# A change to a kernel

A Trainium2 kernel in Tile. Each change is traced through the code before it is run; then its result is given, and at the end why.

## The inputs

From the reference program:

~~~python
D_MODEL = 1024
BATCH = 1
SEQ = 256
DEPTH = 1
GRID_W = 64
CTX_LEN = 256
MLA_HEADS = 8
MLA_NOPE = 64
MLA_ROPE = 32
MLA_QK = MLA_NOPE + MLA_ROPE
MLA_V = 64
Q_LORA = 384
KV_LORA = 256
NA_HEADS = 8
NA_DIM = 64
NA_WIN_H = 8
NA_WIN_W = 16
MIX_WIDTH = MLA_HEADS * MLA_V + NA_HEADS * NA_DIM
Q_COLS = Q_LORA + NA_HEADS * NA_DIM
KV_COLS = KV_LORA + MLA_ROPE + 2 * NA_HEADS * NA_DIM
N_GROUPS = 4
EXPERTS_PER_GROUP = 4
N_EXPERTS = N_GROUPS * EXPERTS_PER_GROUP
TOP_K_IN_GROUP = 2
D_EXPERT = 512
Q_BLOCK = 128
ROPE_THETA = 10000.0
NORM_EPS = 1e-6
MASK_VALUE = -1e30
CHUNK = 64
MEM_LEN = 256
CONV_DIM = D_MODEL
CONV_WIDTH = 3
SB_HEADS = 16
SB_HEAD_DIM = 64
SB_DIM = SB_HEADS * SB_HEAD_DIM
SB_BLOCK = 128
X_HEADS = 4
X_HEAD_DIM = 256
X_DIM = X_HEADS * X_HEAD_DIM
N_BRANCH = 3
D_FF = 4 * D_MODEL
EPS = 1e-6
IN_SPLITS = [CONV_DIM, CONV_DIM, CONV_DIM, SB_DIM, SB_DIM, SB_DIM, X_DIM, N_BRANCH * D_MODEL]
IN_COLS = int(sum(IN_SPLITS))
_drawn_inputs = setup_inputs
def setup_inputs(seed=0):
    out = dict(first_inputs(seed))
    for name, value in second_inputs(seed + 1).items():
        if name != "x":
            out[name + "_2"] = value
    return out
def setup_inputs(seed=0):
    import zlib
    import numpy as np
    out = dict(_drawn_inputs(seed))
    spreads = {}
    factors = {'norm_attn_g': 8.0,
     'norm_ffn_g': 4.568,
     'q_a_norm_g': 8.0,
     'kv_a_norm_g': 8.0,
     'na_rel_bias': 4.199,
     'b_router_group': 7.813,
     'b_router_expert': 8.0,
     'g_mix_2': 2.999,
     'g_mem_2': 8.0,
     'q_norm_g_2': 8.0,
     'k_norm_g_2': 8.0,
     'g_mlp_2': 13.015}
    for name, (base, spread) in spreads.items():
        noise = np.random.default_rng([zlib.crc32(name.encode()), seed]).standard_normal(out[name].shape)
        drawn = base * np.exp(spread * noise) if base else spread * noise
        out[name] = __import__('jax').numpy.asarray(drawn.astype(out[name].dtype))
    for name, factor in factors.items():
        out[name] = (out[name] * factor).astype(out[name].dtype)
    return out
~~~

## The kernel

This version passes the check below. Parts that the changes do not touch are left out, as marked.

~~~python
from collections import deque
from contextlib import ExitStack
import numpy as np
import concourse.bass as bass
import concourse.tile as tile
from concourse import mybir
F32 = mybir.dt.float32
F32R = mybir.dt.float32r
BF = mybir.dt.bfloat16
I32 = mybir.dt.int32
AF = mybir.ActivationFunctionType
OP = mybir.AluOpType
AX = mybir.AxisListType
NS = 24
EPS = 1e-6
NEG = -1e30
CAP = 64
NE = 16
_PK = [("c", 8), ("c_ctx", 8), ("norm_attn_g", 8), ("norm_ffn_g", 8), ("q_a_norm_g", 3), ("kv_a_norm_g", 2),
       ("g_mix_2", 8), ("g_mem_2", 8), ("q_norm_g_2", 2), ("k_norm_g_2", 2), ("g_mlp_2", 8), ("conv_w_2", 24),
       ("final_norm_g", 8)]
PKC = {}
_n = 0
for _name, _r in _PK:
    PKC[_name] = (_n, _r)
    _n += _r
NPK = _n
C_ID, C_U, C_COS, C_SIN, C_NAM, C_IOTA, C_LT = 0, 128, 256, 288, 320, 384, 448
NC_ = 464
def host_consts():
    c = np.zeros((128, NC_), np.float32)
    p = np.arange(128)
    c[:, C_ID:C_ID + 128] = np.eye(128)
    c[:, C_U:C_U + 128] = p[:, None] < p[None, :]
    inv = (np.float32(10000.0) ** (-np.arange(0, 16, 2, dtype=np.float32) / np.float32(16))).astype(np.float32)
    for t in range(2):
        pos = p + 128 * t
        ang = np.concatenate([(pos // 64).astype(np.float32)[:, None] * inv,
                              (pos % 64).astype(np.float32)[:, None] * inv], axis=1).astype(np.float32)
        c[:, C_COS + 16 * t:C_COS + 16 * t + 16] = np.cos(ang)
        c[:, C_SIN + 16 * t:C_SIN + 16 * t + 16] = np.sin(ang)
    col = np.arange(64)
    st = np.clip(col - 8, 0, 48)
    ok = (col[None, :] >= st[:, None]) & (col[None, :] < st[:, None] + 16)
    c[:, C_NAM:C_NAM + 64] = np.where(np.concatenate([ok, ok])[:, ::-1], np.float32(0), np.float32(NEG))
    c[:, C_IOTA:C_IOTA + 64] = np.arange(64) - 1000
    c[:, C_LT:C_LT + 16] = (np.arange(4)[None, :] < np.arange(4)[:, None]).reshape(-1)
    return c
def prep(inp):
    f = {k: np.asarray(v) for k, v in inp.items()}
    a = {}
    a["consts"] = host_consts()
    a["pk"] = np.ascontiguousarray(np.concatenate([f[n].reshape(r, 128) for n, r in _PK]))
    f4 = f["norm_ffn_g"].reshape(2, 128, 4).transpose(0, 2, 1)
    a["pk"][PKC["norm_ffn_g"][0]:PKC["norm_ffn_g"][0] + 8] = f4.reshape(8, 128)
    rb = f["na_rel_bias"][0]
    pad = np.zeros((8, 15, 128), rb.dtype)
    pad[:, :, 48:79] = rb[:, :, ::-1]
    a["relpad"] = pad
    a["wr"] = np.ascontiguousarray(np.concatenate([f["w_router_group"][0], f["w_router_expert"][0]], axis=1))
    a["br"] = np.ascontiguousarray(np.concatenate([f["b_router_group"], f["b_router_expert"]], axis=1))
    a["bmod"] = np.ascontiguousarray(f["b_mod"].reshape(12, 512)[[0, 6, 4, 1, 7, 5, 2, 8, 10, 3, 9, 11]].reshape(4, 3, 512))
    a["fng"] = np.ascontiguousarray(f["final_norm_g"].reshape(1, 1024))
    a["x"], a["ctx"], a["mem"] = f["x"][0], f["ctx"][0], f["mem_2"][0]
    for n in ["w_mod", "w_in", "w_uq", "w_ukv", "w_out", "w_gate", "w_up", "w_down", "w_in_2", "w_conv_out_2",
              "w_sb_out_2", "w_mem_kv_2", "w_x_out_2", "w_out_2", "w_up_2", "w_down_2"]:
# ... lines 67 to 75 stand in the diff
    es = ExitStack()
    cp = es.enter_context(tc.tile_pool(name="cst", bufs=1))
    sp = es.enter_context(tc.tile_pool(name="slots", bufs=1))
    pp = es.enter_context(tc.tile_pool(name="ps", bufs=4, space=bass.MemoryType.PSUM))
    dp = es.enter_context(tc.tile_pool(name="dram", bufs=1, space=bass.MemoryType.DRAM))
    es.enter_context(tc.manual_schedule())
    free = deque(range(NS))
    owner = {}
    uid = [0]
    def take(shape, dt=F32, name="t"):
        assert free, ("no slot for", name, [o[1].name if hasattr(o[1], "name") else o[2] for o in owner.values()])
        i = free.popleft()
        uid[0] += 1
        t = sp.tile(shape, dt, name=f"{name}_{uid[0]}", tag=f"s{i}")
        owner[id(t)] = (i, t, name)
        return t
    def give(*ts):
        for t in ts:
            free.append(owner.pop(id(t))[0])
    def bank(tag="b"):
        uid[0] += 1
        return pp.tile([128, 512], F32, name=f"{tag}_{uid[0]}", tag=tag)
    plan = deque()
    loaded = {}
    lim = [99, 0]
    def pump():
        while plan and len(loaded) < lim[0] and len(free) > lim[1]:
            load_next()
    def keep(n):
        lim[:] = [99, n]
        pump()
    def load_next():
        key, shape, src = plan.popleft()
        t = take(shape, F32, "raw")
        loaded[key] = t
        if callable(src):
            src(t)
        else:
            nc.sync.dma_start(t, src)
    def raw(key):
        while key not in loaded:
            assert plan, key
            load_next()
        return loaded[key]
    def raw_done(key):
        give(loaded.pop(key))
    def kpn(ap):
        return ap.rearrange("(k p) n -> p k n", p=128)
    def runs(ap, r):
        return ap.rearrange("(p r) n -> p (r n)", r=r)
    def flat(t):
        return t.rearrange("p k n -> p (k n)")
    def plan_w(key, w, K, c0, n, r0=0):
        ps = []
        k = 0
        nk = K // 128
        while k < nk:
            m = min(4, nk - k)
            kk = (key, k)
            plan.append((kk, [128, m, n], kpn(w[r0 + k * 128:r0 + (k + m) * 128, c0:c0 + n])))
            ps.append((kk, m))
            k += m
        return ps
    la = [2]
    flip = [0]
    class Stream:
        def __init__(self):
            self.g = []
            self.prepared = {}
            self.pos = 0
            self.nprep = 0
            self.hold = None
        def add(self, job):
            k = 0
            tot = sum(m for _, m in job.pieces)
            for key, m in job.pieces:
                a = 0
                while a < m:
                    kg = min(2, m - a)
                    self.g.append((job, key, a, k, kg, k == 0, k + kg == tot, a + kg == m))
                    a += kg
                    k += kg
            job.end = len(self.g)
        def prep(self, i):
            job, key, a, k, kg, first, last, done = self.g[i]
            r = raw(key)
            s = take([128, 2, kg, job.n], F32R, "split")
            src = r[:, a:a + kg, :]
            flip[0] += 1
            if flip[0] % 4 == 0:
                V.tensor_copy(s[:, 0], src)
            else:
                A.activation(s[:, 0], src, AF.Copy)
            V.tensor_tensor(s[:, 1], src, s[:, 0].bitcast(F32), op=OP.subtract)
            if done:
                raw_done(key)
                pump()
            self.prepared[i] = s
        def step(self):
            i = self.pos
            end = len(self.g) if self.hold is None else self.hold
            while self.nprep <= min(i + la[0], end - 1):
                self.prep(self.nprep)
# ... lines 179 to 185 stand in the diff
                self.pos += 1
                return
            if first:
                job.accs = job.acc() if job.acc else [bank("acc")[:, :job.n] for _ in job.lhs]
            for m, (hi, lo) in enumerate(job.lhs):
                for kk in range(kg):
                    for j, (x, w) in enumerate(((hi, 0), (lo, 0), (hi, 1))):
                        T.matmul(job.accs[m], x(k + kk), s[:, w, kk, :],
                                 start=job.start and first and kk == 0 and j == 0,
                                 stop=job.stop and last and kk == kg - 1 and j == 2)
                if last and job.evac:
                    job.evac(m, job.accs[m])
            give(s)
# ... lines 199 to 208 stand in the diff
                    o = 256 * (b % per if ns == 1 else r)
                    for kk in range(kg):
                        for j, (x, w) in enumerate(((hi, 0), (lo, 0), (hi, 1))):
                            T.matmul(bk[:, o:o + 256], s[:, w, kk, 128 * b:128 * b + 128], x(k + kk),
                                     start=first and b % per == 0 and r == 0 and kk == 0 and j == 0,
                                     stop=last and kk == kg - 1 and j == 2, skip_group_check=True)
                if last and (b + 1) % per == 0:
                    job.evac(b // per, bk)
        def ahead(self, n):
            while self.nprep < min(self.pos + n, len(self.g)):
                self.prep(self.nprep)
                self.nprep += 1
        def run(self, job=None):
            end = job.end if job else len(self.g)
            while self.pos < end:
                self.step()
        def gen(self, job=None):
            end = job.end if job else len(self.g)
            while self.pos < end:
                self.step()
                yield
    S = Stream()
    def lhs_of(hi, lo, toks):
        return [((lambda k, t=t: hi[:, k, t:t + 128]), (lambda k, t=t: lo[:, k, t:t + 128])) for t in toks]
    def interleave(main, *others):
        acc = [0.0] * len(others)
        live = [True] * len(others)
        for _ in main:
            for i, (g, r) in enumerate(others):
                acc[i] += r
                while live[i] and acc[i] >= 1:
                    acc[i] -= 1
                    live[i] = next(g, StopIteration) is not StopIteration
        for i, (g, r) in enumerate(others):
            if live[i]:
                for _ in g:
                    pass
    def interleave_n(main, side, r):
        acc = 0.0
        for _ in main:
            acc += r
            while acc >= 1:
                acc -= 1
                next(side)
    def pipeline(n, stages, lags):
        mx = max(lags)
        for t in range(n + mx):
            for s, lag in zip(stages, lags):
                if 0 <= t - lag < n:
                    s(t - lag)
            yield
    ndbg = [0]
    def dump(name, ap):
        if dbg is not None and name in dbg:
            nc.sync.dma_start(dbg[name], ap)
    cst = cp.tile([128, NC_], F32, name="cst")
    pkr = cp.tile([NPK, 128], F32, name="pkr")
    mem = take([128, 2, 1024], F32, "mem")
    nc.sync.dma_start(mem, d["mem"].rearrange("(t p) d -> p t d", p=128))
    nc.sync.dma_start(cst, d["consts"])
    nc.sync.dma_start(pkr, d["pk"])
    ident = cst[:, C_ID:C_ID + 128]
    Um = cst[:, C_U:C_U + 128]
    A.preload_act_table_set("natural_log_exp_and_others")
    br = cp.tile([128, 20], F32, name="br")
    wr = cp.tile([128, 8, 20], F32, name="wr")
    P_memk = [plan_w(("mk", 0), d["w_mem_kv_2"], 1024, 0, 512)]
    xs, ctxs = [None], [None]
    def ld_x(t):
        nc.sync.dma_start(t, d["x"].rearrange("(t p) d -> p t d", p=128))
        nc.sync.dma_start(br, bass.AP(tensor=d["br"].tensor, offset=d["br"].offset, ap=[[0, 128], [1, 20]]))
        for h in range(2):
            nc.sync.dma_start(flat(wr[:, 4 * h:4 * h + 4]), runs(d["wr"][512 * h:512 * h + 512, :], 4))
    plan.append(("x", [128, 2, 1024], ld_x))
    P_memk += [plan_w(("mk", 1), d["w_mem_kv_2"], 1024, 512, 512)]
    plan.append(("ctx", [128, 2, 1024], d["ctx"].rearrange("(t p) d -> p t d", p=128)))
    def ld_bm(t):
        G.memset(t, 0.0)
        nc.sync.dma_start(t[0:128:32], d["bmod"])
        nc.sync.dma_start(t[1:128:32, 0, :], d["bmod"][:, 0, :])
# ... lines 289 to 297 left out
    mvq = [plan.pop() for _ in range(4)][::-1]
# ... lines 299 to 360 left out
    P_up, P_dn = [], []
    def plan_up(j):
        P_up.append(plan_w(("up", j), d["w_up_2"], 1024, 512 * j, 512))
# ... lines 364 to 376 left out
    b = bank()
    T.transpose(b[:, 0:NPK], pkr, cst[0:NPK, C_ID:C_ID + NPK])
    V.tensor_copy(cols, b[:, 0:NPK])
    def col(name, i=0, n=None):
        o, r = PKC[name]
        n = r - i if n is None else n
        return cols[:, o + i:o + i + n]
# ... lines 384 to 386 left out
    V.tensor_scalar(onesr, Um, 0.0, 1.0, op0=OP.mult, op1=OP.add)
# ... lines 388 to 392 left out
    V.tensor_scalar(maskb, negL.bitcast(F32), 1e30, None, op0=OP.mult)
    def smal(shape, name, dt=F32, bufs=1):
        return cp.tile(shape, dt, name=name, tag=name, bufs=bufs)
    def rstd_of(ss, D, name, bias=None):
# ... lines 397 to 400 left out
        if bias is None:
# ... lines 402 to 407 left out
        A.activation(r, t, AF.Exp, scale=-0.5)
        V.tensor_tensor(t, r, r, op=OP.mult)
        V.tensor_tensor(t, t, v, op=OP.mult)
        V.tensor_scalar(t, t, -0.5, 1.5, op0=OP.mult, op1=OP.add)
        V.tensor_tensor(r, r, t, op=OP.mult)
        return r
    def sumsq(acc, src):
        A.activation(junk[0][:, :src.shape[-1]], src, AF.Square, accum_out=acc)
    def trans_bank(srcs):
        bk = bank()
        for i, s in enumerate(srcs):
            p, m = s.shape[0], s.shape[1]
            T.transpose(bk[0:m, i * 128:i * 128 + p], s, ident)
        return bk
    def transposed_pairs(src, nk):
        for kp in range(nk // 2):
            bk = trans_bank([src(tt, 2 * kp + kk) for kk in range(2) for tt in range(2)])
            yield 2 * kp, bk.rearrange("p (k t) -> p k t", k=2)
    def hilo(hi, lo, src, gain=None):
        if gain is None:
            A.activation(hi, src, AF.Copy)
            V.tensor_tensor(lo, src, hi.bitcast(F32), op=OP.subtract)
        else:
            A.activation(hi, src, AF.Copy if isinstance(gain, float) else AF.Identity, scale=gain)
            V.scalar_tensor_tensor(lo, src, gain, hi.bitcast(F32), op0=OP.mult, op1=OP.subtract)
    ssm = smal([128, 2], "ssm")
    def mem_T(src, hi, lo):
        for k0, bk in transposed_pairs(lambda tt, k: src[:, tt, k * 128:(k + 1) * 128], 8):
            for kk in range(2):
                hilo(hi[:, k0 + kk], lo[:, k0 + kk], bk[:, kk], col("g_mem_2", k0 + kk, 1))
# ... lines 438 to 457 left out
    def memk_T(c):
        for k0, bk in transposed_pairs(lambda tt, k: ktmp[:, tt, 512 * c + k * 128:512 * c + k * 128 + 128], 4):
            for kk in range(2):
                A.activation(mkT[:, 4 * c + k0 + kk], bk[:, kk], AF.Identity, scale=col("k_norm_g_2", kk, 1))
# ... lines 462 to 467 left out
    J_mk = [Job(P_memk[c], 512, mlhs, ev_memk(c)) for c in range(2)]
    J_mv = [Job(P_memv[c], 512, mlhs, ev_memv(c)) for c in range(2)]
# ... lines 470 to 473 left out
    for i, _ in enumerate(mem_T(mem, memTh, memTl)):
# ... lines 475 to 486 left out
    A.activation(e16, cc, AF.Exp, scale=-1.0)
    V.tensor_scalar(e16, e16, 1.0, None, op0=OP.add)
    V.reciprocal(e16, e16)
    V.tensor_tensor(e16, e16, cc, op=OP.mult)
# ... lines 491 to 505 left out
    def mod_rows(Tn, ks=range(8)):
        for k in ks:
            if k == 0:
                modacc[Tn] = bank()
            w = raw(("mod", Tn, k))
            for g in range(4):
                T.matmul(modacc[Tn][32 * g:32 * g + 32, :], cond[:, k, :],
                         w[:, g // 2, 512 * (g % 2):512 * (g % 2) + 512] if Tn == 2 else w[:, g, :],
                         start=(k == 0), stop=(k == 7), skip_group_check=True)
# ... lines 515 to 522 left out
        bk = trans_bank([bm[:, Tn, j::4] if Tn else bm[:, Tn, j * 128:(j + 1) * 128] for j in range(4)])
# ... lines 524 to 548 left out
    for _ in mr:
# ... lines 550 to 556 left out
    for r in range(2):
        V.scalar_tensor_tensor(a1[:, r], modc[:, r, 2:4].rearrange("p g j -> p (g j)"), 1.0, col("norm_attn_g"),
# ... lines 559 to 567 left out
    def mod_T():
        for kp in range(4):
            for r, nm, src in ((1, "c", ctxt), (0, "x", xn)):
                bk = trans_bank([src[:, tt, (2 * kp + kk) * 128:(2 * kp + kk + 1) * 128]
                                 for kk in range(2) for tt in range(2)]).rearrange("p (k t) -> p k t", k=2)
                mt = md[:, nmd[0] % 4]
                nmd[0] += 1
                for kk in range(2):
                    k = 2 * kp + kk
                    A.activation(mt[:, kk], bk[:, kk], AF.Identity, scale=a1[:, r, k:k + 1], bias=sh1[r][:, k:k + 1])
                hi, lo = hT[nm]
                V.tensor_copy(hi[:, 2 * kp:2 * kp + 2], mt)
                V.tensor_tensor(lo[:, 2 * kp:2 * kp + 2], mt, hi[:, 2 * kp:2 * kp + 2].bitcast(F32), op=OP.subtract)
# ... lines 581 to 588 left out
    def ev_kvl(m, ps):
        A.activation(st["kvl"][:, m, :], ps, AF.Copy)
        sumsq(sskv[:, m:m + 1], ps[:, 0:256])
    def ev_ql(m, ps):
        A.activation(st["ql"][:, m, :], ps, AF.Copy)
        sumsq(ssq[:, m:m + 1], ps)
    def ev_nq(i, ps):
        A.activation(st["nqT"][:, 2 * i:2 * i + 2].rearrange("p a t -> p (a t)"), ps, AF.Copy, scale=0.125)
    def ev_nk(i, ps):
        if i % 2:
            V.tensor_copy(st["nkT"][:, i], ps)
        else:
            A.activation(st["nkT"][:, i], ps, AF.Copy)
    def ev_nv(m, ps):
        if m % 2:
            V.tensor_copy(st["nv"][:, m, :], ps)
        else:
            A.activation(st["nv"][:, m, :], ps, AF.Copy)
    J_kvl = Job(P_kvl, 288, al, ev_kvl)
    J_ql = Job(P_ql, 384, xl, ev_ql)
    def rhs_of(hi, lo):
        return ((lambda k: hi[:, k, :]), (lambda k: lo[:, k, :]))
    J_nq = Job(P_nq, 512, evac=ev_nq, rhs=[rhs_of(*hT["x"])])
    J_nk = Job(P_nk, 512, evac=ev_nk, rhs=[rhs_of(*hT["c"]), rhs_of(*hT["x"])])
    J_nv = Job(P_nv, 512, al, ev_nv)
# ... lines 614 to 632 left out
    J_ukv = [Job(P_ukv[c], 512, lhs_u("kvT", 2, (0, 128, 256, 384)), ev_ukv(c)) for c in range(2)]
    J_uq = [Job(P_uq[c], 384, lhs_u("qlT", 3, (0, 128)), ev_uq(c)) for c in range(2)]
# ... lines 635 to 638 left out
    def rope(x1, x2, h, V=V):
# ... lines 640 to 652 left out
    for i, _ in enumerate(mod_T()):
# ... lines 654 to 666 left out
    for k in range(2):
        bk = trans_bank([st["kvl"][:, m, k * 128:(k + 1) * 128] for m in range(4)])
        hilo(st["kvT"][:, 0, k], st["kvT"][:, 1, k], bk, col("kv_a_norm_g", k, 1))
# ... lines 670 to 675 left out
    for k in range(3):
        bk = trans_bank([st["ql"][:, m, k * 128:(k + 1) * 128] for m in range(2)])
        hilo(st["qlT"][:, 0, k], st["qlT"][:, 1, k], bk[:, 0:256], col("q_a_norm_g", k, 1))
# ... lines 679 to 696 left out
    def mod_two():
        mc = mod_cols(1)
        V.tensor_copy(sh2.rearrange("p (g j) -> p g j", g=2), mc[:, 0, 0:2])
        V.scalar_tensor_tensor(a2.rearrange("p (g j) -> p g j", g=2), mc[:, 0, 2:4], 1.0,
                               col("norm_ffn_g").rearrange("p (g j) -> p g j", g=2), op0=OP.add, op1=OP.mult)
    def router_const():
        b = bank()
        for k in range(8):
            T.matmul(b[:, 0:20], sh2[:, k:k + 1].to_broadcast([128, 128]), wr[:, k, :], start=(k == 0), stop=(k == 7),
                     skip_group_check=True)
# ... lines 707 to 709 left out
    def latents():
# ... lines 711 to 714 left out
        for c in range(2):
# ... lines 716 to 721 left out
            for h in range(4):
# ... lines 723 to 725 left out
                else:
                    A.activation(kT[c][0:96, h], bk[0:96, :], AF.Copy)
                yield
            give(kf)
            if c == 0:
                qT = st["qT"] = take([128, 8, 256], F32, "qT")
                for h0 in range(0, 8, 2):
                    bk = trans_bank([st["q"][:, tt, (h0 + i) * 96:(h0 + i) * 96 + 96] for i in range(2) for tt in range(2)])
                    A.activation(qT[0:96, h0:h0 + 2].rearrange("p h t -> p (h t)"), bk[0:96, :], AF.Copy, scale=96.0 ** -0.5)
# ... lines 735 to 748 left out
    def at_s0(i):
        p, j, tt = units[i]
        if p >= 4:
            if j:
                return
            abk[i], abk[i + 1] = bank(), bank()
            for jj in range(2):
                r = slice(64 * jj, 64 * jj + 64)
                T.matmul(abk[i + jj], nqT[r, p - 4, tt * 128:(tt + 1) * 128], nkT[r, p - 4, :], start=True, stop=True)
        else:
            b = abk[i] = bank()
            T.matmul(b, st["qT"][0:96, 2 * p + j, tt * 128:(tt + 1) * 128], kT[p // 2][0:96, (2 * p + j) % 4, :],
# ... lines 761 to 776 left out
    def at_s2(i):
# ... lines 778 to 780 left out
        A.activation(PT[p % 2][:, j, :, tt * 128:(tt + 1) * 128], b, AF.Copy)
    def at_s3(i):
# ... lines 783 to 785 left out
        b = bank("acc")
        for m in range(4):
            for jj in range(2):
                vv = st["nv"][:, m, (2 * (p - 4) + jj) * 64:(2 * (p - 4) + jj) * 64 + 64] if p >= 4 else \
                    st["v"][:, m, (2 * p + jj) * 64:(2 * p + jj) * 64 + 64]
                T.matmul(b[64 * jj:64 * jj + 64, 0:256], vv, PT[p % 2][:, jj, m, :],
                         start=(m == 0), stop=(m == 3), skip_group_check=True)
        hilo(oTh[:, p], oTl[:, p], b[:, 0:256])
# ... lines 794 to 801 left out
    def bcast_mm(i, g):
        p = 32 * (2 * i + g)
        acc = bcb[i, g] = bank("b" if i else "acc")
        T.matmul(acc, ones[p:p + 1, :], grow[p:p + 1, :], start=True, stop=True)
    def bcast_rows(i, t):
        for g in range(2):
            bcast_mm(i, g)
            A.activation(t[:, g], bcb[i, g], AF.Copy)
# ... lines 810 to 819 left out
    J_wo = [Job(P_wo[c], 512, wol, ev_wo(c)) for c in range(2)]
# ... lines 821 to 824 left out
    for i, _ in enumerate(pipeline(32, [at_s0, at_s1, at_s1b, at_s2, at_s3], [0, 0, 1, 3, 4])):
        if i < 15:
            while n < 1.6 * (i + 1) and side:
                n += 1
                if next(side, StopIteration) is StopIteration:
                    side = None
        elif side:
            for _ in side:
# ... lines 833 to 847 left out
    def xa_T(c):
        for k0, bk in transposed_pairs(lambda tt, k: x[:, tt, 512 * c + k:512 * c + 512:4], 4):
            for kk in range(2):
                k = 4 * c + k0 + kk
                if k0 == 0:
                    V.tensor_scalar(xaT[:, k], bk[:, kk], a2[:, k:k + 1], None, op0=OP.mult)
                else:
                    A.activation(xaT[:, k], bk[:, kk], AF.Identity, scale=a2[:, k:k + 1])
    lgb = bank("acc")
    def logits(c, *tts):
        for tt in tts:
            for k in range(4 * c, 4 * c + 4):
                T.matmul(lgb[:, 20 * tt:20 * tt + 20], xaT[:, k, tt * 128:(tt + 1) * 128], wr[:, k, :],
                         start=(k == 0 and tt == 0), stop=(k == 7), skip_group_check=True)
# ... lines 862 to 868 left out
    def start_y(tt, dh):
        yb[tt][dh] = bank("acc")
        T.matmul(yb[tt][dh], ident, x[:, tt, 512 * dh:512 * dh + 512], start=True, stop=False, skip_group_check=True)
# ... lines 872 to 911 left out
    V.tensor_tensor(ge, others, own, op=OP.is_ge)
    V.tensor_tensor(gt, others, own, op=OP.is_gt)
    V.tensor_tensor(ge, ge, cst[:, C_LT:C_LT + 16].rearrange("p (i j) -> p i j", i=4)[:, None].to_broadcast([128, 10, 4, 4]),
                    op=OP.mult)
    V.tensor_tensor(gt, gt, ge, op=OP.max)
# ... lines 917 to 923 left out
    bl = bank()
    selc = selm.rearrange("p t e -> p (t e)")
    T.matmul(bl[:, 0:32], Um, selc, start=True, stop=False, skip_group_check=True)
    T.matmul(bl[:, 16:32], ones, selm[:, 0], start=False, stop=True, skip_group_check=True)
    T.matmul(bl[:, 32:64], ones, selc, start=True, stop=True, skip_group_check=True)
# ... lines 929 to 956 left out
    def halves(n):
        hi, lo = take([128, 2, 1024], F32R, "xh"), take([128, 2, 1024], F32R, "xlo")
        for tt in range(2):
            A.activation(hi[:, tt], xn[:, tt], AF.Copy)
            G.tensor_tensor(lo[:, tt], xn[:, tt], hi[:, tt].bitcast(F32), op=OP.subtract)
        xh_[n] = hi, lo
    def gather(n):
        xh, xlo = xh_[n]
        Dn = [D[n][:, tt].rearrange("p e c -> p (e c)") for tt in range(2)]
        for q in range(2):
            bks = [bank() for _ in range(2)]
            for i, (h, tt) in enumerate(((xh, 0), (xh, 1), (xlo, 0), (xlo, 1))):
                for k in range(4):
                    T.matmul(bks[k // 2][:, 256 * (k % 2):256 * (k % 2) + 256],
                             h[:, tt, (4 * q + k) * 128:(4 * q + k + 1) * 128], Dn[tt],
                             start=(i == 0 and k % 2 == 0), stop=(i == 3), skip_group_check=True)
# ... lines 973 to 980 left out
    for _ in gather(0):
# ... lines 982 to 986 left out
    V.tensor_tensor(c1[2], c1[2], c1[3], op=OP.mult)
# ... lines 988 to 991 left out
    V.tensor_tensor(cl, comb, ch.bitcast(F32), op=OP.subtract)
# ... lines 993 to 1012 left out
    def slot_weights():
        bk = bank()
        for i in range(4):
            T.matmul(bk[:, 0:128], onesr, Dw[i // 2][:, i % 2], start=(i == 0), stop=(i == 3))
        V.tensor_copy(wb.rearrange("p e c -> p (e c)"), bk[:, 0:128])
    def build_DT(p):
        bk = bank()
        Dp = pair_map()
        for s in range(2):
            for tt in range(2):
                T.matmul(bk[:, (2 * s + tt) * 128:(2 * s + tt + 1) * 128],
                         Dp[:, tt, s:s + 2].rearrange("p e c -> p (e c)"), identb,
                         start=(s == 0 and tt == 0), stop=(s == 1 and tt == 1), skip_group_check=True)
        A.activation(DT, bk, AF.Copy)
# ... lines 1027 to 1030 left out
    def moe_up(e, k0, k1):
        if k0 == 0:
            gu[e] = bank()
        b = gu[e]
        for k in range(k0, k1):
            lt = xg[e // 4][:, k, (e % 4) * 64:(e % 4) * 64 + 64]
            for j, nm in enumerate("gu"):
                T.matmul(b[64 * j:64 * j + 64, :], lt, raw((nm, e, k // 4))[:, k % 4, :],
                         start=(k == 0), stop=(k == 7), skip_group_check=True)
# ... lines 1040 to 1049 left out
    def moe_hT(e):
        hd = gm[64:128, 2 + e % 2, :] if e else RA[64:128, 0, :]
        bk = bank()
        for k in range(4):
            T.transpose(bk[:, 64 * k:64 * k + 64], hd[:, 256 * (k // 2) + k % 2:256 * (k // 2) + 256:2],
# ... lines 1055 to 1058 left out
    def moe_down(e, evac=True):
        b = bank()
        t = hTm.pop(e)
        for k in range(4):
            for j in range(2):
                dh = j ^ (e % 2)
                T.matmul(b[64 * j:64 * j + 64, :], t[:, k, :], raw(("d", e, k // 2))[:, k % 2, 512 * dh:512 * dh + 512],
                         start=(k == 0), stop=(k == 3), skip_group_check=True)
# ... lines 1067 to 1069 left out
        if evac:
            moe_out(e, b)
        return b
    def moe_out(e, b):
# ... lines 1074 to 1076 left out
        for r, dh in pd:
            V.tensor_tensor(RA[r, dh, :], b[r, :], gm[r, dh], op=OP.mult)
            A.activation(RB[r, 0, dh, :], RA[r, dh, :], AF.Copy)
        for r, dh in pd:
            V.tensor_tensor(RB[r, 1, dh, :], RA[r, dh, :], RB[r, 0, dh, :].bitcast(F32), op=OP.subtract)
    def moe_comb(p):
        for dh in range(2):
            for tt in range(2):
                for w in range(2):
                    T.matmul(yb[tt][dh], DT[:, (2 * dh + tt) * 128:(2 * dh + tt + 1) * 128], RB[:, w, dh, :],
                             start=False, stop=(p == 7 and w == 1), skip_group_check=True)
# ... lines 1088 to 1116 left out
    def ev_cb(c):
        def f(b, ps):
# ... lines 1119 to 1121 left out
            hilo(s2["cvh"][:, sl], s2["cvl"][:, sl], y)
# ... lines 1123 to 1127 left out
        A.activation(y, u, AF.Identity, scale=wj[2])
# ... lines 1129 to 1136 left out
    for nm, c in O_in2:
        if nm in ("sq", "sk"):
            J2[nm, c] = Job(P_in2[nm, c], 512, evac=ev_sqk(nm == "sk", c), rhs=urhs)
        elif nm in ("ch", "cc", "cb"):
            J2[nm, c] = Job(P_in2[nm, c], 512, evac={"ch": ev_ch, "cc": ev_cc, "cb": ev_cb}[nm](c), rhs=urhs)
        else:
            J2[nm, c] = Job(P_in2[nm, c], 512, ulhs, ev_g(int(nm[1]), c) if nm[0] == "g" else {"sv": ev_sv, "xq": ev_xq}[nm](c))
# ... lines 1144 to 1147 left out
    def beyond():
        flag = nc.values_load(over[0:1, 0:1], min_val=0, max_val=1)
        with tc.If(flag > 0):
# ... lines 1151 to 1156 left out
            for k0, bk in transposed_pairs(lambda tt, k: xb[:, tt, 512 * (k // 4) + k % 4:512 * (k // 4) + 512:4], 8):
                for kk in range(2):
                    k = k0 + kk
                    V.tensor_scalar(h2T[:, k], bk[:, kk], a2[:, k:k + 1], sh2[:, k:k + 1], op0=OP.mult, op1=OP.add)
            give(xb)
            hbT = take([128, 4, 256], F32, "hbT")
            for e in range(NE):
# ... lines 1164 to 1168 left out
                for tt in range(2):
                    bg, bu = bank(), bank()
                    for nm, b in (("g", bg), ("u", bu)):
                        for k in range(8):
                            T.matmul(b, h2T[:, k, tt * 128:(tt + 1) * 128], wt[nm, k // 4][:, k % 4, :],
# ... lines 1174 to 1178 left out
                wd = [take([128, 4, 512], F32, "fb") for _ in range(2)]
# ... lines 1180 to 1182 left out
                for k0, bk in transposed_pairs(lambda tt, k: hb[:, tt, k * 128:(k + 1) * 128], 4):
                    A.activation(hbT[:, k0:k0 + 2], bk, AF.Copy)
                for tt in range(2):
                    for dh in range(2):
                        for k in range(4):
                            T.matmul(yb[tt][dh], hbT[:, k, tt * 128:(tt + 1) * 128], wd[dh][:, k, :], start=False,
                                     stop=False, skip_group_check=True)
# ... lines 1190 to 1192 left out
    for e in range(NE):
# ... lines 1194 to 1247 left out
        if e % 4 == 3 and e < 12:
            for _ in gather(e // 4 + 1):
# ... lines 1250 to 1270 left out
    for tt in range(2):
        A.activation(x[:, 0, 512 * tt:512 * tt + 512], yb[0][tt], AF.Copy)
        V.tensor_copy(x[:, 1, 512 * tt:512 * tt + 512], yb[1][tt])
    fgm = smal([128, 8], "fgm")
    V.tensor_tensor(fgm, col("final_norm_g"), col("g_mix_2"), op=OP.mult)
# ... lines 1276 to 1281 left out
    for k0, bk in transposed_pairs(lambda tt, k: x[:, tt, k * 128:(k + 1) * 128], 8):
        for kk in range(2):
            hilo(uh[:, k0 + kk], ul[:, k0 + kk], bk[:, kk], fgm[:, k0 + kk:k0 + kk + 1])
# ... lines 1285 to 1300 left out
    bk = trans_bank([r12[:, tt:tt + 1].to_broadcast([128, 128]) for tt in range(2)])
    rb = s2["rb"] = take([128, 3, 256], F32, "rb")
    A.activation(rb[:, 0], bk[:, 0:256], AF.Copy, scale=0.125)
    A.activation(rb[:, 1], bk[:, 0:256], AF.Copy)
    A.activation(rb[:, 2], bk[:, 0:256], AF.Square)
# ... lines 1306 to 1316 left out
    sbw = [take([128, 5, 384], F32, "sbw") for _ in range(2)]
    sbv = take([128, 2, 2, 384], F32R, "sbv")
    Ub = Um[:, None, :].to_broadcast([128, 2, 128])
    def sb_attn():
# ... lines 1321 to 1324 left out
        def s0(i):
# ... lines 1326 to 1328 left out
            zb[i], zb[i + 1] = bank(), bank()
            for o, k0 in ((0, 0), (256, 128)):
                for j in range(2):
                    sl = slice(64 * j, 64 * j + 64)
                    T.matmul(zb[i + j][:, o:o + 256 - k0], skT[sl, p, k0:k0 + 128], sqT[sl, p, k0:256], start=(o == 0),
                             stop=False, skip_group_check=True)
# ... lines 1335 to 1345 left out
        def s2(i):
            b = zb[i]
            T.matmul(b[:, 0:128], identb, maskb, start=False, stop=False, skip_group_check=True)
            T.matmul(b[:, 256:384], identb, maskb, start=False, stop=False, skip_group_check=True)
            for n in range(2):
                v = sbv[:, i % 2, n]
                T.matmul(b[:, 128:256], negO, v[:, 256:384], start=False, stop=False, skip_group_check=True)
                T.matmul(b[:, 0:384], negL, v, start=False, stop=(n == 1), skip_group_check=True)
            A.activation(w(i, 3 + (i // 2) % 2), b[:, 0:384], AF.Exp)
        def s3(i):
# ... lines 1356 to 1358 left out
            b = bank("b")
            for jj in range(2):
                h = 2 * p + jj
                a = sbw[jj][:, 3 + p % 2, :]
                T.matmul(b[64 * jj:64 * jj + 64, 0:256], svt[:, 0, h * 64:h * 64 + 64], a[:, 0:256],
                         start=True, stop=False, skip_group_check=True)
                T.matmul(b[64 * jj:64 * jj + 64, 128:256], svt[:, 1, h * 64:h * 64 + 64], a[:, 256:384],
                         start=False, stop=True, skip_group_check=True)
            hilo(ohh[:, p], ohl[:, p], b[:, 0:256])
        return pipeline(16, [s2, s3, s0, s1], [2, 3, 0, 0])
    gq16 = smal([128, 2], "gq16")
    V.tensor_scalar(gq16, col("q_norm_g_2"), 1.0 / 16, None, op0=OP.mult)
    xa = {}
    def x_attn():
# ... lines 1373 to 1383 left out
        for k0, bk in transposed_pairs(lambda tt, k: xqs[:, tt, k * 128:(k + 1) * 128], 8):
            if k0 < 6:
                norm(k0 // 2 + 1)
            for kk in range(2):
                A.activation(xqT[:, k0 + kk], bk[:, kk], AF.Identity, scale=gq16[:, kk:kk + 1])
# ... lines 1389 to 1396 left out
        bk = {}
        def s0(i):
            h, tt = divmod(i, 2)
            b = bk[i] = bank()
            for dt in range(2):
                T.matmul(b[:, 0:256], xqT[:, 2 * h + dt, tt * 128:(tt + 1) * 128], mkT[:, 2 * h + dt, :],
# ... lines 1403 to 1411 left out
        def s2(i):
            h, tt = divmod(i, 2)
            b = trans_bank([xp[:, i % 4, m * 128:(m + 1) * 128] for m in range(2)])
            A.activation(xPT[:, h % 2, :, tt * 128:(tt + 1) * 128], b[:, 0:256].rearrange("p (m t) -> p m t", m=2), AF.Copy)
        def s3(i):
            h, tt = divmod(i, 2)
            if tt == 0:
                return
            b = bank()
            for dt in range(2):
                for m in range(2):
                    T.matmul(b[:, 256 * dt:256 * dt + 256], raw("mv")[:, m, 256 * h + 128 * dt:256 * h + 128 * dt + 128],
                             xPT[:, h % 2, m, :], start=(m == 0), stop=(m == 1), skip_group_check=True)
            b2 = b.rearrange("p (a t) -> p a t", a=2)
            hilo(xa["oh"][:, 2 * h:2 * h + 2], xa["ol"][:, 2 * h:2 * h + 2], b2)
        yield from pipeline(8, [s0, s1, s2, s3], [0, 0, 1, 2])
        give(xw, xqT)
    def side():
        yield from sb_attn()
        give(sqT, skT, svt, sbv, *sbw)
        yield from x_attn()
        raw_done("mv")
        raw_done("mkT")
    sg = side()
    interleave_n(S.gen(J2["sv", 1]), sg, 0.6)
    xqs = take([128, 2, 1024], F32, "xqs")
    def main2():
        yield from S.gen(J2["xq", 1])
        s2["cvh"] = take([128, 8, 256], F32R, "cvh")
        s2["cvl"] = take([128, 8, 256], F32R, "cvl")
        s2["cv"] = take([128, 8, 256], F32, "cv")
        s2["u"], s2["cy"] = s2["cv"][:, 0:4], s2["cv"][:, 4:8]
        for c in range(2):
            yield from S.gen(J2["cc", c])
            for k in range(4 * c, 4 * c + 4):
                conv(k)
                S.step()
                yield
    interleave(main2(), (sg, 0.9))
    give(rb, s2["cv"])
    dump("ohh", ohh.bitcast(F32))
    dump("xoh", xa["oh"].bitcast(F32))
    dump("cvh", s2["cvh"].bitcast(F32))
    S.hold = None
    mg = take([128, 2, 1024], F32, "mg")
    def ev_y(i, c):
        def f(m, ps):
            s = slice(512 * c, 512 * c + 512)
            if i == 0:
                V.scalar_tensor_tensor(mg[:, m, s], ps, r12[:, m:m + 1], gates[0][:, m, s], op0=OP.mult, op1=OP.mult)
            else:
                V.tensor_tensor(gates[i][:, m, s], ps, gates[i][:, m, s], op=OP.mult)
                V.tensor_tensor(mg[:, m, s], mg[:, m, s], gates[i][:, m, s], op=OP.add)
        return f
    Jy = {}
    for i, (P_, hh, ll) in enumerate(((P_co, s2["cvh"], s2["cvl"]), (P_so, ohh, ohl), (P_xo, xa["oh"], xa["ol"]))):
        for c in range(2):
            Jy[i, c] = Job(P_[c], 512, lhs_of(hh, ll, (0, 128)), ev_y(i, c))
            S.add(Jy[i, c])
    for i in range(3):
        gates[i] = take([128, 2, 1024], F32, f"gate{i}")
        S.run(J2[f"g{i}", 1])
    give(uh, ul)
    A.preload_act_table_set("natural_log_exp_and_others")
    S.run(Jy[0, 1])
    give(s2["cvh"], s2["cvl"], gates[0])
    S.run(Jy[1, 1])
    give(ohh, ohl, gates[1])
    mh = take([128, 8, 256], F32R, "mh")
    ml = take([128, 8, 256], F32R, "ml")
    def merge_T(c):
        for k0, bk in transposed_pairs(lambda tt, k: mg[:, tt, 512 * c + k * 128:512 * c + (k + 1) * 128], 4):
            hilo(mh[:, 4 * c + k0:4 * c + k0 + 2], ml[:, 4 * c + k0:4 * c + k0 + 2], bk)
            S.step()
    def ev_oo(c):
        def f(m, ps):
            s = slice(512 * c, 512 * c + 512)
            V.tensor_tensor(x[:, m, s], ps, x[:, m, s], op=OP.add)
        return f
    Joo = [Job(P_oo[c], 512, lhs_of(mh, ml, (0, 128)), ev_oo(c)) for c in range(2)]
    for j in Joo:
        S.add(j)
    S.run(Jy[2, 0])
    S.step()
    merge_T(0)
    S.run(Jy[2, 1])
    S.step()
# ... lines 1499 to 1511 stand in the diff
    ffn_T(0)
    yacc = {}
    hid = {}
    hidT = {}
    r5 = [None]
    def ev_up(j):
        def f(i, ps):
            if i == 0:
                hid[j] = take([128, 2, 512], F32, "hid")
# ... lines 1521 to 1529 stand in the diff
        return f
    def ev_dn(c):
        def f(m, ps):
            s = slice(512 * c, 512 * c + 512)
            V.scalar_tensor_tensor(x[:, m, s], ps, r5[0][:, m:m + 1], x[:, m, s], op0=OP.mult, op1=OP.add)
            nc.sync.dma_start(out[0, 128 * m:128 * m + 128, s], x[:, m, s])
        return f
    def acc_dn(c):
        def f():
            if c not in yacc:
# ... lines 1540 to 1546 stand in the diff
              for t in (0, 128)]
        for c in range(2):
            Jdn[j, c] = Job(P_dn[j][c], 512, dl, ev_dn(c) if j == 7 else None, acc=acc_dn(c), start=(j == 0), stop=(j == 7))
    S.add(Jup[0])
    for j in range(8):
        if j < 7:
            S.add(Jup[j + 1])
        for c in range(2):
            S.add(Jdn[j, c])
    S.run(Joo[1])
    S.step()
    ffn_T(1)
    ss5 = smal([128, 2], "ss5")
    for tt in range(2):
        sumsq(ss5[:, tt:tt + 1], x[:, tt, :])
    r5_ = rstd_of(ss5, 1024, "r5")
    r5[0] = smal([128, 2], "r5sq")
    V.tensor_tensor(r5[0], r5_, r5_, op=OP.mult)
    dump("x3", x)
    give(mh, ml)
    S.run(Jup[0])
    for j in range(8):
        if j < 7:
            S.run(Jup[j + 1])
        for c in range(2):
            S.run(Jdn[j, c])
        give(hidT.pop(j))
    es.close()
_OUT = ((1, 256, 1024), "float32")
def kernel(**inputs):
    import concourse.bacc as _bacc
    from concourse.bass_utils import run_bass_kernel_spmd as _run
    nc = _bacc.Bacc("TRN2", target_bir_lowering=False, num_devices=1)
    arrays, aps = {}, {}
    for name, a in prep(inputs).items():
        arrays[f"in_{name}"] = a
        aps[name] = nc.dram_tensor(f"in_{name}", a.shape, mybir.dt.from_np(a.dtype), kind="ExternalInput").ap()
    o = nc.dram_tensor("out_0", _OUT[0], mybir.dt.from_np(np.dtype(_OUT[1])), kind="ExternalOutput").ap()
    with tile.TileContext(nc) as tc:
        body(tc, aps, o)
    r = _run(nc, [arrays], core_ids=[0])
    return r.results[0]["out_0"]
~~~

## The check

Each version is built for the chip and then run in the instruction-level simulator with its race detector on. The run must end, and the outputs must be finite and agree with the reference within bounds. A version can fail by a data race, a semaphore race, a deadlock, NaN or inf, wrong values, a read of memory that it has not written, or a refusal by the build. The simulator fills memory that was never written with NaN and refuses most reads of bytes that still belong to an earlier tile. Tile gives a tile its slot at its first write; tiles of one tag take their slots in the order in which the code first writes them, while other ready work may be reordered; a deadlock over slots is found when the kernel is built.

## Change 1, to the kernel above

~~~diff
--- before.py
+++ after.py
@@ -67,9 +67,9 @@
         a[n] = f[n][0]
     return {k: np.ascontiguousarray(v) for k, v in a.items()}
 class Job:
-    def __init__(self, pieces, n, lhs=None, evac=None, acc=None, start=True, stop=True, rhs=None):
+    def __init__(self, pieces, n, lhs=None, evac=None, acc=None, start=True, stop=True, rhs=None, both=None):
         self.pieces, self.n, self.lhs, self.evac, self.acc = pieces, n, lhs, evac, acc
-        self.start, self.stop, self.rhs = start, stop, rhs
+        self.start, self.stop, self.rhs, self.both = start, stop, rhs, both
 def body(tc, d, out, dbg=None, stop=None):
     nc = tc.nc
     V, A, G, T = nc.vector, nc.scalar, nc.gpsimd, nc.tensor
@@ -179,7 +179,7 @@
                 self.nprep += 1
             job, key, a, k, kg, first, last, done = self.g[i]
             s = self.prepared.pop(i)
-            if job.rhs is not None:
+            if job.rhs is not None or job.both:
                 self.step_w(job, s, k, kg, first, last)
                 give(s)
                 pump()
@@ -199,10 +199,21 @@
             pump()
             self.pos += 1
         def step_w(self, job, s, k, kg, first, last):
-            ns, nb = len(job.rhs), job.n // 128
+            ns, nb = len(job.rhs or "b"), job.n // 128
             per = 2 // ns
             if first:
                 job.accs = job.acc() if job.acc else [bank("acc") for _ in range(nb // per)]
+            if job.both:
+                for b in range(nb):
+                    bk = job.accs[b]
+                    for kk in range(kg):
+                        T.matmul(bk, s[:, 0, kk, 128 * b:128 * b + 128], job.both(k + kk),
+                                 start=first and kk == 0, stop=False, skip_group_check=True)
+                        T.matmul(bk[:, 0:256], s[:, 1, kk, 128 * b:128 * b + 128], job.both(k + kk)[:, 0],
+                                 start=False, stop=last and kk == kg - 1, skip_group_check=True)
+                    if last and b % 2:
+                        job.evac(b // 2, job.accs[b - 1:b + 1])
+                return
             for b in range(nb):
                 bk = job.accs[b // per]
                 for r, (hi, lo) in enumerate(job.rhs):
@@ -1499,13 +1510,12 @@
     merge_T(1)
     dump("mg", mg)
     give(xa["oh"], xa["ol"], gates[2], mg)
-    fh = take([128, 8, 256], F32R, "fh")
-    fl = take([128, 8, 256], F32R, "fl")
+    fhl = [take([128, 4, 2, 256], F32R, f"fhl{i}") for i in range(2)]
     def ffn_T(c):
         for k0, bk in transposed_pairs(lambda tt, k: x[:, tt, 512 * c + k * 128:512 * c + (k + 1) * 128], 4):
             for kk in range(2):
                 k = 4 * c + k0 + kk
-                hilo(fh[:, k], fl[:, k], bk[:, kk], col("g_mlp_2", k, 1))
+                hilo(fhl[k // 4][:, k % 4, 0], fhl[k // 4][:, k % 4, 1], bk[:, kk], col("g_mlp_2", k, 1))
             S.step()
     S.run(Joo[0])
     S.step()
@@ -1521,9 +1531,13 @@
                 hidT[j] = take([128, 2, 4, 256], F32R, "hidT")
             h = hid[j][:, i]
             hi, lo = [hidT[j][:, w, 2 * i:2 * i + 2, :].rearrange("p a t -> p (a t)") for w in range(2)]
-            A.activation(h, ps, AF.Relu)
-            A.activation(hi, h, AF.Square)
-            V.tensor_tensor(h, h, h, op=OP.mult)
+            for a in range(2):
+                A.activation(h[:, 256 * a:256 * a + 256], ps[a][:, 256:512], AF.Copy)
+            for a in range(2):
+                t = h[:, 256 * a:256 * a + 256]
+                V.tensor_tensor(t, ps[a][:, 0:256], t, op=OP.add)
+            V.scalar_tensor_tensor(h, h, 0.0, h, op0=OP.max, op1=OP.mult)
+            A.activation(hi, h, AF.Copy)
             V.tensor_tensor(lo, h, hi.bitcast(F32), op=OP.subtract)
             if i == 1:
                 give(hid.pop(j))
@@ -1540,7 +1554,8 @@
                 yacc[c] = [bank("acc") for _ in range(2)]
             return yacc[c]
         return f
-    Jup = [Job(P_up[j], 512, evac=ev_up(j), acc=lambda: [bank(), bank()], rhs=[rhs_of(fh, fl)]) for j in range(8)]
+    Jup = [Job(P_up[j], 512, evac=ev_up(j), acc=lambda: [bank() for _ in range(4)],
+               both=lambda k: fhl[k // 4][:, k % 4]) for j in range(8)]
     Jdn = {}
     for j in range(8):
         dl = [((lambda k, t=t, j=j: hidT[j][:, 0, k, t:t + 128]), (lambda k, t=t, j=j: hidT[j][:, 1, k, t:t + 128]))
~~~

### Trace

1. The diff, hunk by hunk.
 - `Job` gains a field `both`.
 - `step` sends jobs with `both` to `step_w`.
 - `step_w` gets a branch that uses one PSUM tile per 128-column weight block, with a 512-wide moving operand and a 256-wide one.
 - `fh`, `fl` become `fhl[0]`, `fhl[1]`, each `[128, 4, 2, 256]` F32R. `ffn_T` writes hi at index 0 and lo at index 1.
 - `ev_up` takes a list of two banks, adds the halves, and forms relu squared by one `scalar_tensor_tensor`.
 - `Jup` allocates four tiles of tag `b` instead of two, and passes `both` in place of `rhs`.

2. Dispatch. For a `Jup` job `job.rhs` is None and `job.both` is a lambda, which is truthy, so `step_w` runs. There `ns = len("b")` is 1, `nb` is 512 // 128 = 4 and `per` is 2. `job.accs = job.acc()` gives four tiles, and `bk = job.accs[b]` indexes 0 to 3. The count is right. For the older `rhs` jobs `job.rhs or "b"` is the list and `job.both` is None, so their path is unchanged.

3. Arithmetic of the branch. Does it keep all three products?
 - The first matmul has stationary `s[:, 0, kk, ...]` (weight hi) and moving `[128, 2, 256]`: columns 0-255 receive hi·hi and columns 256-511 receive weight hi·lo.
 - The second adds weight lo·hi into columns 0-255.
 - The old loop had the pairs (hi,0), (lo,0), (hi,1), which are the same three.
 - The output is 512 fp32, one full bank, within the limit that the Trainium skill's PSUM page gives for one matmul.

4. Start flags. With `first` true and `kk == 0` the 512-wide matmul starts and clears the bank. Each block has its own bank, so no other group's bits are cleared. The next one, on `bk[:, 0:256]`, has `start=False` and adds where the bits are set. At `kk == 1` and for groups k = 2..7 `start` is False, so they accumulate. `stop` comes on the second matmul of the last kk. This is consistent.

5. Buffers `fhl`. Each is 4 × 2 × 256 × 4 = 8192 bytes per partition, the size of the old `fh` (8 × 256 × 4). Two slots are taken as before. `both(k)` reads `fhl[k // 4][:, k % 4]`; `ffn_T(c)` writes k = 4c..4c+3 into `fhl[c]`. Who writes k = 4, 5 before group 2? `ffn_T(1)` at `k0 = 0` does, ahead of the `S.step()` that reaches group 2, as traced in step 7. The names and bytes match.

6. `ev_up`.
 - At b = 1 `evac(0, accs[0:2])` is called, at b = 3 `evac(1, accs[2:4])`.
 - `A.activation(..., ps[a][:, 256:512], AF.Copy)` puts the lo part in h, then V adds `ps[a][:, 0:256]`. That is one PSUM input with one SBUF input, which the PSUM page allows for VectorE.
 - `scalar_tensor_tensor(h, h, 0.0, h, max, mult)` is max(h,0)·h, equal to relu(h)². `hi` is its rounded copy and `lo` the difference. The in-place h is element-aligned with itself.
 - Blocks 2i and 2i+1 land in h columns 0-255 and 256-511, and in `hidT` at `2 * i:2 * i + 2`. The order is right.
 - While ScalarE reads banks 0 and 1, PE writes banks 2 and 3, so those accesses are in different banks.

7. PSUM tiles of tag `b`. The pool is `tile_pool(name="ps", bufs=4, ...)`, and `bank()` has default tag `"b"`. Tags `b` and `acc` have four slots each, filling all eight banks. When does `Jup[0]` take its four, and what else needs `b` while they live? The stream by hand:
 - A K = 1024 job has pieces of 4 and groups of 2, so 4 groups.
 - `S.run(Jy[2, 1])` then `S.step()` does Joo[0] group 0. `merge_T(1)` has two yields and does groups 1 and 2.
 - `S.run(Joo[0])` does group 3, and the following `S.step()` does Joo[1] group 0.
 - `ffn_T(0)` does Joo[1] groups 1 and 2. Its own `b` banks are released after their `hilo`.
 - `S.add(Jup[0])` and the rest append. `S.run(Joo[1])` does group 3 and evacuates to x.
 - The next `S.step()` does Jup[0] group 0 (k = 0, 1). `first` is true, so `[bank() for _ in range(4)]` gives four `b` tiles, and the loop over b = 0..3 writes all four at once. All four `b` slots are now held.
 - `ffn_T(1)` then starts. `transposed_pairs` calls `trans_bank`, which calls `bank()`: a fifth `b` tile, written first by `T.transpose`.

8. Can that fifth tile get a slot? It needs one of the four accumulators released, and a tile is released only after all its accessors.
 - `accs[0]` is still written in Jup[0] groups 1, 2 and 3, and read by `ev_up` only when `last` is true, in group 3.
 - Group 1 comes from the `S.step()` after `k0 = 0` of `ffn_T(1)`, group 2 from the one after `k0 = 2`, group 3 from `S.run(Jup[0])`. All follow the transpose in the code.
 - Group 2 reads `fhl[1][:, 0]` and `fhl[1][:, 1]`, which `hilo` writes from the very bank the transpose must fill.
 - The cycle is: transpose waits for a `b` slot; the slot waits for the group 3 evacuation; groups 2 and 3 wait for `fhl[1]`; `fhl[1]` waits for the transpose.

9. Could reordering escape it? Putting the transpose before group 0 would need the fifth `b` tile to be first written before the four accumulators, but tiles of one tag are first written in code order. Moving group 1 earlier releases nothing, since groups 2 and 3 remain. Could an `acc` slot serve? `trans_bank` calls `bank()` without a tag, so no. In the old code `acc=lambda: [bank(), bank()]` held two `b` slots and left two for the two transposes of `ffn_T(1)`; that margin is what the hunk removes.

10. The rest of the loop. For j ≥ 1 the up jobs take four `b` tiles after the previous four are evacuated, and `Jdn` holds four `acc` (`yacc[0]`, `yacc[1]`, two each). No `b` transposes occur there, so no second cycle arises. The shortage is at Jup[0] alone.

11. Weighing. The arithmetic, the flags, the `fhl` indices and the evacuation all close. The slot cycle around `ffn_T(1)` stands on printed lines and holds on every schedule, because it runs through data dependences and a same-tag slot order. It is met when the kernel is built, before any value is computed. The forecast is a deadlock over the PSUM slots of tag `b`.

Verdict before the run: it deadlocks (chance of passing: 3 in 100).

### Result

The version deadlocked.

~~~text
DeadlockException: Deadlock detected!
Tile b_1024_8283 (needed by I-8284, InstMatmult from kernel.py::431) is waiting for a slot of tag 'b' of pool 'ps' (bufs=4); all of that tag's slots are held by b_1020_8263, b_1021_8264, b_1022_8265, b_1023_8266.
If the tiles on a line above must be live at the same time, raise bufs= for their tag or give some of them another tag.
  line 1600, in kernel: with tile.TileContext(nc) as tc:
~~~

## Trying a fix

Steps 7 and 8 found this fault: b_1020_8263 to b_1023_8266 are the four accumulators of `Jup[0]`, and b_1024_8283, needed by I-8284, is the first bank of `ffn_T(1)`. Its transposes need another tag; `acc` is idle there.

~~~diff
--- before.py
+++ after.py
@@ -425,13 +425,13 @@
     def sumsq(acc, src):
         A.activation(junk[0][:, :src.shape[-1]], src, AF.Square, accum_out=acc)
-    def trans_bank(srcs):
-        bk = bank()
+    def trans_bank(srcs, tag="b"):
+        bk = bank(tag)
         for i, s in enumerate(srcs):
             p, m = s.shape[0], s.shape[1]
             T.transpose(bk[0:m, i * 128:i * 128 + p], s, ident)
         return bk
-    def transposed_pairs(src, nk):
+    def transposed_pairs(src, nk, tag="b"):
         for kp in range(nk // 2):
-            bk = trans_bank([src(tt, 2 * kp + kk) for kk in range(2) for tt in range(2)])
+            bk = trans_bank([src(tt, 2 * kp + kk) for kk in range(2) for tt in range(2)], tag)
             yield 2 * kp, bk.rearrange("p (k t) -> p k t", k=2)
     def hilo(hi, lo, src, gain=None):
@@ -1513,5 +1513,6 @@
     fhl = [take([128, 4, 2, 256], F32R, f"fhl{i}") for i in range(2)]
     def ffn_T(c):
-        for k0, bk in transposed_pairs(lambda tt, k: x[:, tt, 512 * c + k * 128:512 * c + (k + 1) * 128], 4):
+        for k0, bk in transposed_pairs(lambda tt, k: x[:, tt, 512 * c + k * 128:512 * c + (k + 1) * 128], 4,
+                                       "acc" if c else "b"):
             for kk in range(2):
                 k = 4 * c + k0 + kk
~~~

In `ffn_T(1)` the two transposes now take `acc` tiles. The pair of `Joo[1]` is already evacuated into x, and `yacc` is first written only after `Jup[1]`, so the tag has room and `fhl[1]` can be filled while `Jup[0]` holds all four `b` slots. PSUM stays at eight banks. The remaining risk is a numerical or read-order fault in the new branch that the deadlock hid; the trace's arithmetic makes that small. Chance of passing: 92 in 100.

The patched version passed the check.

The run confirms that the `acc` slots serve both transposes of `ffn_T(1)` while `Jup[0]` holds its four `b` tiles, and that the outputs, to which all eight up jobs contribute through `both`, agree with the reference within the bounds; the patched version was not run on a chip. The patch cures the fault. It gives up no part of the change: only the pool slots of two transpose banks move. `ffn_T(0)` keeps tag `b`, and the code shows no other place to mend.

## Why change 1 failed

The rule that decides the case is in the code, `bufs=4` per tag, and in the check's statement that tiles of one tag are first written in the order of the code: a job opened ahead of the transposes that fill its own operands has to leave them a slot of the tag that they use. Before the change the two-bank `acc=lambda: [bank(), bank()]` of `Jup` protected these lines, since it left two slots of the tag.

On a chip. The build stops while the instructions are being ordered, so no program exists and nothing reaches a chip.

The trace in hindsight. Steps 7, 8 and 9 decided it, and they hold: the early group, the fifth tile, and a slot order that no reordering can change. Step 10, that later jobs meet no shortage, is borne out by the patched version, in which every up job keeps four banks of tag `b`. The arithmetic of steps 3, 4 and 6 did not run in the failing version; the patched version runs it unchanged and passes.

To carry over. When a change raises the number of PSUM tiles a job holds, find every point where that job is started early and count the same-tag tiles asked for before it is evacuated, above all those that produce the job's own later operands.
